# A conditioned decoder layer: convolution branch, attention heads, gated feed-forward

A Trainium2 kernel in Tile, and a series of changes to it. Each change is traced through the code, then its result is given.

The kernel runs one decoder layer on a 512 by 1024 input, with most operands split into a high and a low part that `mm3` multiplies in three matmuls. The opening broadcasts `c` through `cps` into `cb`, squares and turns the rows of `x`, forms the modulated pieces `u` and accumulates the first GLU blocks in eight PSUM banks. The body then runs convolution, attention heads, output projection and feed-forward, whose results leave through `last_out`. Tiles come from tagged pools, the largest being tag `"t"` with 44 slots. `in_order` and the tables of `given_order` fix the order on VectorE, ScalarE and GpSimd, SP and PE follow the code through `manual_schedule`, and semaphores follow from the traced reads and writes.

## The inputs

The reference program's inputs, by name, type and shape:

~~~text
x: float32 [1, 512, 1024]
c: float32 [1, 1024]
ada_w: float32 [1, 1024, 6144]
ada_b: float32 [1, 6144]
mix_pre_g: float32 [1, 1024]
mix_post_g: float32 [1, 1024]
w_in: float32 [1, 1024, 6152]
qk_conv_w: float32 [1, 4, 2048]
qk_conv_b: float32 [1, 2048]
igate_b: float32 [1, 4]
fgate_b: float32 [1, 4]
ml_norm_g: float32 [1, 1024]
cv_dw_w: float32 [1, 31, 1024]
cv_dw_b: float32 [1, 1024]
cv_ln_g: float32 [1, 1024]
cv_ln_b: float32 [1, 1024]
w_out: float32 [1, 2048, 1024]
ffn_pre_g: float32 [1, 1024]
ffn_post_g: float32 [1, 1024]
ffn_up: float32 [1, 1024, 5632]
ffn_conv_w: float32 [1, 3, 5632]
ffn_conv_b: float32 [1, 5632]
ffn_down: float32 [1, 2816, 1024]
~~~

## The kernel

This version passes the check below. Parts that the changes do not touch are left out, as marked.

~~~python
from contextlib import ExitStack, contextmanager
import numpy as np
import concourse.bass as bass
import concourse.tile as tile
from concourse import mybir
from concourse._compat import with_exitstack
from concourse.masks import make_identity
F32 = mybir.dt.float32
F32R = mybir.dt.float32r
BF16 = mybir.dt.bfloat16
AF = mybir.ActivationFunctionType
ALU = mybir.AluOpType
PSUM = bass.MemoryType.PSUM
P = 128
D = 1024
T = 512
KT = D // P
NT = T // P
H = 4
DH = 256
DFF = 2816
NF = DFF // P
CK = 31
LATER = 100000
EPS = 1e-6
SLOTS = 44
ADAS = 2
SIDE = 5
CVS = 4
WSLOTS = 20
RAWS = 2
VEC = {}
_n = 0
for _name, _w in [
    ("ada_b", 48), ("mix_pre_g", 8), ("mix_post_g", 8), ("ffn_pre_g", 8), ("ffn_post_g", 8),
    ("ml_norm_g", 8), ("cv_dw_b", 8), ("cv_ln_g", 8), ("cv_ln_b", 8), ("qk_conv_b", 16),
    ("ffn_conv_b", 44), ("qk_conv_w", 64), ("cv_dw_w", 248), ("ffn_conv_w", 132), ("gate_b", 32),
]:
    VEC[_name] = (_n, _n + _w)
    _n += _w
NVEC = _n
MIX = [*range(6), *range(8, 14), 6, 7, 14, 15]
@with_exitstack
def decoder_layer(ctx, tc, w_glu0, x, xT, c, adaT, vecs, w_glu, w_qko, w_v0, w_v, w_out, w_up, w_down, out):
    nc = tc.nc
    V, S, G, PE = nc.vector, nc.scalar, nc.gpsimd, nc.tensor
    const = ctx.enter_context(tc.tile_pool(name="const", bufs=1))
    slots = ctx.enter_context(tc.tile_pool(name="slots", bufs=SLOTS))
    wpool = ctx.enter_context(tc.tile_pool(name="wpool", bufs=WSLOTS))
    raws = ctx.enter_context(tc.tile_pool(name="raws", bufs=RAWS))
    upool = ctx.enter_context(tc.tile_pool(name="upool", bufs=1))
    dram = ctx.enter_context(tc.tile_pool(name="dram", bufs=1, space=bass.MemoryType.DRAM))
    adas = ctx.enter_context(tc.tile_pool(name="adas", bufs=ADAS))
    vpool = ctx.enter_context(tc.tile_pool(name="vpool", bufs=2))
    cvs = ctx.enter_context(tc.tile_pool(name="cvs", bufs=CVS))
    small = ctx.enter_context(tc.tile_pool(name="small", bufs=6))
    psum = ctx.enter_context(tc.tile_pool(name="psum", bufs=1, space=PSUM))
    @contextmanager
    def in_order():
        traced = nc.cur_bb.bb.instructions
        first = traced[-1]
        yield
        a = next(i for i in reversed(range(len(traced))) if traced[i] is first) + 1
        last = {}
        for ins in traced[a:]:
            if ins.engine in (V.engine, S.engine, G.engine):
                if ins.engine in last:
                    tc.add_manual_dep(ins, last[ins.engine].name, mybir.DependencyInfo(mybir.DependencyClass.NoSync, mybir.DependencyReason.DATA),
                                      reason="program order")
                last[ins.engine] = ins
    @contextmanager
    def given_order(table, heads_of):
        traced = nc.cur_bb.bb.instructions
        first = traced[-1]
        yield
        a = next(i for i in reversed(range(len(traced))) if traced[i] is first) + 1
        for eng, text in table.items():
            mine = [ins for ins in traced[a:] if ins.engine == eng.engine]
            runs = [[int(z) for z in t.split("-")] for t in text.split()]
            order = [k for r in runs for k in range(r[0], r[-1] + 1)]
            assert sorted(order) == list(range(len(mine)))
            for k, n in zip(order, order[1:]):
                tc.add_manual_dep(mine[n], mine[k].name, mybir.DependencyInfo(mybir.DependencyClass.NoSync, mybir.DependencyReason.DATA),
                                  reason="written order")
            if eng in heads_of:
                ahead = next(ins for ins in reversed(traced[:a]) if ins.engine == eng.engine)
                tc.add_manual_dep(mine[order[heads_of[eng]]], ahead.name, mybir.DependencyInfo(mybir.DependencyClass.NoSync, mybir.DependencyReason.DATA),
                                  reason="written order")
    def slot(name, dt=F32):
        return slots.tile([P, T], dt, tag="t", name=name)
    def mmbank(name):
        return psum.tile([P, T], F32, tag="mm", bufs=4, name=name)
    def atbank(name):
        return psum.tile([P, T], F32, tag="at", bufs=2, name=name)
    cspool = tc.tile_pool(name="cspool", bufs=1, space=PSUM)
    cps = cspool.__enter__().tile([P, D], F32, name="cps")
    cvpool = []
    def cvbank(name):
        return cvpool[0].tile([P, T], F32, tag="cv", name=name)
    ident = const.tile([P, P], F32, name="ident")
    make_identity(nc, ident)
    ones = const.tile([P, P], F32, name="ones")
    V.memset(ones, 1.0)
    tri = const.tile([P, P], F32, name="tri")
    G.affine_select(out=tri, in_=ones, pattern=[[1, P]], compare_op=ALU.is_ge, fill=0.0, base=0, channel_multiplier=-1)
    cmask = const.tile([P, P], F32, name="cmask")
    V.memset(cmask, 0.0)
    G.affine_select(out=cmask, in_=cmask, pattern=[[1, P]], compare_op=ALU.is_ge, fill=1e30, base=0, channel_multiplier=-1)
    zero = const.tile([P, 1], F32, name="zero")
    V.memset(zero, 0.0)
    mhalf = const.tile([P, NT], F32, name="mhalf")
    V.memset(mhalf, -0.5)
    vec = const.tile([P, NVEC], F32, name="vec")
    cb = const.tile([P, D], F32, name="cb")
    nc.sync.dma_start(cb[:1, :], c.rearrange("(a n) -> a n", a=1))
    xall = upool.tile([P, NT, D], F32, tag="ul", name="xall")
    xn = [[xall[:, tt, hf * T : (hf + 1) * T] for hf in range(2)] for tt in range(NT)]
    for tt in range(NT):
        (nc.scalar if tt % 2 else nc.sync).dma_start(xall[:, tt, :], x[tt * P : (tt + 1) * P, :])
    FIRST = VEC["mix_pre_g"][1]
    def vcol(name, i):
        a = VEC[name][0] + i
        return vec[:, a : a + 1]
    def vcols(name, i, n):
        a = VEC[name][0] + i
        return vec[:, a : a + n]
    for hf in range(2):
        PE.matmul(cps[:, hf * T : (hf + 1) * T], ones[:1, :], cb[:1, hf * T : (hf + 1) * T], start=True, stop=True)
    first_silu = const.tile([P, 1], F32, name="first_silu")
    S.activation(first_silu, zero, AF.Silu)
    mod = const.tile([P, 48], F32, name="mod")
    spare = []
    def ada_block(i, behind):
        if i % 6 < 4 and 24 <= i < 40:
            r = spare[0][:, 2 * (i % 6) : 2 * (i % 6) + 2, :].rearrange("p j t -> p (j t)")
        else:
            r = adas.tile([P, D], F32, tag="ada", name=f"ada_{i}")
        nc.scalar.dma_start(r, adaT[i // 2][:, (i % 2) * D : (i % 2 + 1) * D])
        junk = small.tile([P, D], BF16, tag="junk", bufs=1, name=f"junk_{i}")
        t = V.scalar_tensor_tensor(out=junk, in0=r, scalar=1.0, in1=cb, op0=ALU.mult, op1=ALU.mult, accum_out=mod[:, i : i + 1])
        tc.add_manual_dep(t.ins, behind.ins.name, mybir.DependencyInfo(mybir.DependencyClass.NoSync, mybir.DependencyReason.DATA),
                          reason="order on VectorE")
    def ada_done(a, b):
        V.tensor_tensor(out=mod[:, a:b], in0=mod[:, a:b], in1=vcols("ada_b", a, b - a), op=ALU.add)
    def w_split(src, name, pool=None, tag="w", eng=None):
        n = src.shape[1]
        pool = pool or wpool
        hi = pool.tile([P, T], F32R, tag=tag, name=f"{name}h")
        lo = pool.tile([P, T], F32R, tag=tag, name=f"{name}l")
        S.activation(hi[:, :n], src, AF.Copy)
        (eng or G).tensor_tensor(out=lo[:, :n], in0=src, in1=hi[:, :n].bitcast(F32), op=ALU.subtract)
        return hi, lo
    def w_load(view, name, pool=None, tag="w"):
        n = view.shape[1]
        r = raws.tile([P, 2048], F32, tag="raw", name=name)
        nc.sync.dma_start(r[:, :n], view)
        return [w_split(r[:, a : min(a + T, n)], f"{name}_{a}", pool, tag) for a in range(0, n, T)]
    def blk(pieces, b):
        hi, lo = pieces[b // 4]
        a = (b % 4) * P
        return hi[:, a : a + P], lo[:, a : a + P]
    def mm3(ps, a, b, start, stop):
        PE.matmul(ps, a[0], b[0], start=start, stop=False)
        PE.matmul(ps, a[0], b[1], start=False, stop=False)
        PE.matmul(ps, a[1], b[0], start=False, stop=stop)
    def colsum(acc, n, name):
        ps = atbank(name)
        for i in range(n // P):
            PE.matmul(ps[:, i : i + 1], acc[:, i * P : (i + 1) * P], ones[:, :1], start=True, stop=True)
        return ps
    def bcast(col, n, name, bank=atbank):
        ps = bank(name)
        for i in range(n // P):
            PE.matmul(ps[:, i * P : (i + 1) * P], col[:, i : i + 1].to_broadcast([P, P]), ident, start=True, stop=True)
        return ps
    def rms_bcast(ps, n, scale, name, bank=atbank):
        m = n // P
        t = small.tile([P, NT], F32, tag="rt", name=f"{name}_t")
        V.tensor_scalar(out=t[:, :m], in0=ps[:, :m], scalar1=scale, scalar2=EPS, op0=ALU.mult, op1=ALU.add)
        r = small.tile([P, NT], F32, tag="rr", name=f"{name}_r")
        G.tensor_tensor(out=r[:, :m], in0=t[:, :m], in1=mhalf[:, :m], op=ALU.pow)
        return bcast(r, n, f"{name}_b", bank)
    def rms_factor(acc, n, scale, name):
        return rms_bcast(colsum(acc, n, f"{name}_s"), n, scale, name)
    RD = float(D) ** 0.5
    first = []
    def first_load(k):
        r = raws.tile([P, 2048], F32, tag="raw", name=f"ada{k}")
        for i in range(2):
            nc.sync.dma_start(r[:, i * D : (i + 1) * D], adaT[k][:, i * D : (i + 1) * D])
        first.append(r)
    first_load(0)
    nc.scalar.dma_start(vec[:, :FIRST], vecs[:, :FIRST])
    opening = in_order()
    opening.__enter__()
    xjunks = [slot(f"xjunk{hf}") for hf in range(2)]
    TURNED = KT // 2
    def x_turn(tt, xs):
        dg = slot(f"dg{tt}")[:, :P]
        V.tensor_scalar(out=dg, in0=ident, scalar1=xs[:, 1:], scalar2=None, op0=ALU.mult)
        for j in range(TURNED):
            PE.matmul(xT_ps[j][:, tt * P : (tt + 1) * P], xn[tt][j // NT][:, j % NT * P : (j % NT + 1) * P], dg, start=True, stop=True)
        PE.matmul(rb_ps[:, tt * P : (tt + 1) * P], ones, dg, start=True, stop=True)
    part = {}
    def ada_sum(k, i):
        if i == 0:
            part[k] = small.tile([P, 2], F32, tag="adap", name=f"adap{k}")
        junk = small.tile([P, D], BF16, tag="junk", bufs=1, name=f"junk{k}_{i}")
        V.scalar_tensor_tensor(out=junk, in0=first[k][:, i * D : (i + 1) * D], scalar=1.0, in1=cb, op0=ALU.mult, op1=ALU.mult,
                               accum_out=part[k][:, i : i + 1])
    xT_ps = [mmbank(f"xT{j}") for j in range(TURNED)]
    rb_ps = atbank("rb")
    last = None
    for tt in range(NT):
        if tt == 2:
            bp1 = const.tile([P, KT], F32, name="bp1")
            V.tensor_scalar(out=bp1, in0=vcols("ada_b", 0, 2 * KT).rearrange("p (j two) -> p j two", two=2)[:, :, 0], scalar1=1.0, scalar2=None,
                            op0=ALU.add)
            g32 = const.tile([P, KT], F32, name="g32")
            V.tensor_scalar(out=g32, in0=vcols("mix_pre_g", 0, KT), scalar1=RD, scalar2=None, op0=ALU.mult)
        xsq = small.tile([P, 2], F32, tag="adap", name=f"xsq{tt}")
        S.activation(xjunks[0], xn[tt][0], AF.Square, accum_out=xsq[:, :1])
        V.scalar_tensor_tensor(out=xjunks[1], in0=xn[tt][1], scalar=1.0, in1=xn[tt][1], op0=ALU.mult, op1=ALU.mult, accum_out=xsq[:, 1:])
        if tt == 1:
            S.activation(cb, cps, AF.Silu)
            cspool.__exit__(None, None, None)
            cvpool.append(ctx.enter_context(tc.tile_pool(name="cvpool", bufs=2, space=PSUM)))
        if tt:
            x_turn(tt - 1, last)
        last = small.tile([P, 2], F32, tag="gsk", name=f"xs{tt}")
        V.tensor_scalar(out=last[:, :1], in0=xsq[:, :1], scalar1=xsq[:, 1:], scalar2=D * EPS, op0=ALU.add, op1=ALU.add)
        G.tensor_tensor(out=last[:, 1:], in0=last[:, :1], in1=mhalf[:, :1], op=ALU.pow)
    ada_sum(0, 0)
    x_turn(NT - 1, last)
    rb = slot("rb_s")
    ada_sum(0, 1)
    xr = [slot(f"xr{j}") for j in range(KT)]
    def x_out(j, eng):
        if eng is S:
            S.activation(xr[j], xT_ps[j], AF.Copy)
        else:
            V.tensor_copy(xr[j], xT_ps[j])
    def u_tiles(name):
        hi = upool.tile([P, KT, T], F32R, tag="uh", name=f"{name}h")
        lo = upool.tile([P, KT, T], F32R, tag="ul", name=f"{name}l")
        return hi, lo, [(hi[:, j, :], lo[:, j, :]) for j in range(KT)]
    _, _, u = u_tiles("u")
    def make_u(j, src, n, gs, sh, rb, hi, lo, name):
        t = slots.tile([P, T], F32, tag="t", name=f"{name}t")[:, :n]
        V.scalar_tensor_tensor(out=t, in0=src, scalar=gs, in1=rb, op0=ALU.mult, op1=ALU.mult)
        S.activation(hi, t, AF.Identity, bias=sh)
        V.scalar_tensor_tensor(out=lo, in0=t, scalar=sh, in1=hi.bitcast(F32), op0=ALU.add, op1=ALU.subtract)
# ... lines 253 to 255 left out
    def glu_weights(i):
        glu_w[i] = w_load(w_glu[i], f"wglu{i}")
    banks0 = [mmbank(f"glu{i}") if i < 4 else atbank(f"glu{i}") if i < 6 else cvbank(f"glu{i}") for i in range(G0)]
    def passes(wk, k, which):
        for a, b in ((0, 0), (1, 0), (0, 1)):
            for i in which:
                PE.matmul(banks0[i], blk(wk, i)[a], u[k][b], start=k == 0 and a == b, stop=False)
    for k in range(KT):
        wk = {}
        r = adas.tile([P, D], F32, tag="ada", name=f"wglu0_{k}")
        nc.sync.dma_start(r, w_glu0[k])
        if k == 0:
            w_hi = wpool.tile([P, T], F32R, tag="w", name="wglu0_0_1h")
# ... lines 269 to 271 left out
        if k == 6:
            nc.sync.dma_start(vec[:, FIRST:], vecs[:, FIRST:])
        if 2 <= k <= TURNED + 1:
            j = TURNED + k - 2
            nc.sync.dma_start(xr[j], xT[j - TURNED])
        gsk = small.tile([P, 2], F32, tag="gsk", name=f"gsk{k}")
        gs, sh = gsk[:, :1], gsk[:, 1:]
        V.tensor_scalar(out=gs, in0=part[k][:, :1], scalar1=bp1[:, k : k + 1], scalar2=g32[:, k : k + 1], op0=ALU.add, op1=ALU.mult)
        V.tensor_scalar(out=sh, in0=part[k][:, 1:], scalar1=vcol("ada_b", 2 * k + 1), scalar2=None, op0=ALU.add)
        hi, lo = u[k]
        if k == 0:
            w_lo = wpool.tile([P, T], F32R, tag="w", name="wglu0_0_1l")
            V.tensor_tensor(out=w_lo, in0=r[:, T:], in1=w_hi.bitcast(F32), op=ALU.subtract)
            wk[1] = w_hi, w_lo
            S.activation(hi, xT_ps[0], AF.Identity, scale=gs, bias=sh)
            S.activation(rb, rb_ps, AF.Copy)
            V.tensor_scalar(out=xr[0], in0=xT_ps[0], scalar1=gs, scalar2=sh, op0=ALU.mult, op1=ALU.add)
            V.tensor_tensor(out=lo, in0=xr[0], in1=hi.bitcast(F32), op=ALU.subtract)
            wk[0] = w_split(r[:, :T], "wglu0_0_0", eng=V)
            for j in range(1, TURNED):
                x_out(j, S)
            for i in range(2):
                ada_sum(1, i)
            passes(wk, k, (6, 7, 4, 5))
            passes(wk, k, range(4))
            continue
        if k >= TURNED:
            V.scalar_tensor_tensor(out=xr[k], in0=xr[k], scalar=gs, in1=rb, op0=ALU.mult, op1=ALU.mult)
        for b in range(2):
            wk[b] = w_split(r[:, b * T : (b + 1) * T], f"wglu0_{k}_{b}", eng=V)
        if k < TURNED:
            S.activation(hi, xr[k], AF.Identity, scale=gs, bias=sh)
            S.activation(xr[k], xr[k], AF.Identity, scale=gs, bias=sh)
        else:
            S.activation(hi, xr[k], AF.Identity, bias=sh)
        if k + 1 < KT:
            ada_sum(k + 1, 0)
        if k < TURNED:
            V.tensor_tensor(out=lo, in0=xr[k], in1=hi.bitcast(F32), op=ALU.subtract)
        else:
            last_u = V.scalar_tensor_tensor(out=lo, in0=xr[k], scalar=sh, in1=hi.bitcast(F32), op0=ALU.add, op1=ALU.subtract)
        if k + 1 < KT:
            ada_sum(k + 1, 1)
        if k < 4:
            passes(wk, k, range(G0))
# ... lines 317 to 320 left out
    body = given_order({
# ... lines 322 to 336 left out
        S: (
# ... lines 338 to 346 left out
            "419 438-439 420-425 457-460 426-427 429-430 476-479 440 431 441-444 480-482 454 483 445 491-493 455 494 448 446-447 495-496 450 449 452 456 451 497 "
            "453 461 498 510-511 464-465 512 462 513 466 514-515 467 463 516 484 517 470 468-469 472 518 471 474 473 519 475 520 485 521-523 487 486 488 524 489 "
            "499 525 490 526 500 527-528 501 504 529 502-503 505-506 508 507 530 509 531-807 813 810 814 818 808 811 819 823 809 812 824 828 815 829 816-817 "
            "820-822 825-827 830-832 835 833 836 834 837-839 843-844 848 840 849 841-842 845-847 850-859"
        ),
        G: (
            "0-5 36 6 37 7 38 8 39 9 41 10-13 42 14-15 43 16-17 44 18-23 40 24 45-46 25 47-50 26-35 68-74 51 75 54 53 55 76 52 77 56 78 57 79 58 61 97 60 62 59 98 "
            "63 99 64 100-103 65 104 67 80 66 81 94 105 82 106 95 83 96 107-109 84 110 87 86 85 88 111-112 89 123 90 124-125 91 126 93 113-114 92 127 115 128 116 "
            "129-130 120-122 131-132 117 119 118 133-138 142-149 139-141 151-154 150 158-166 155-157 167-197 202-205 210-211 198-201 212-217 206-209 218-307"
        ),
    }, {V: 5, S: 1})
    body.__enter__()
    for i, ps in enumerate(banks0):
        glu_ps[i // 2, i % 2] = ps
    def behind(op, other):
        tc.add_manual_dep(op.ins, other.ins.name, mybir.DependencyInfo(mybir.DependencyClass.NoSync, mybir.DependencyReason.DATA),
                          reason="order on VectorE")
    cvx = [None] * KT
    def glu_gate(i):
        t = slot(f"gt{i}")
        S.activation(t, glu_ps[i, 1], AF.Tanh, scale=0.5)
        V.scalar_tensor_tensor(out=t, in0=t, scalar=1.0, in1=glu_ps[i, 0], op0=ALU.add, op1=ALU.mult)
        cvx[i] = t
    def proj(ps, pieces, off):
        for k in range(KT):
            mm3(ps, blk(pieces, off + k), u[k], k == 0, k == KT - 1)
# ... lines 373 to 381 left out
    cvw = const.tile([P, CK * KT], F32, name="cvw")
    behind(V.tensor_scalar(out=cvw, in0=vcols("cv_dw_w", 0, CK * KT), scalar1=0.5, scalar2=None, op0=ALU.mult), last_u)
    vs = [None] * H
    SPLIT = (H - 1,)
    gz = const.tile([P, NT, 2 * H], F32, name="gz")
    GB = 2 * H
    def make_v(h):
        n = DH + (0 if h else GB)
        wv = []
        for q in range(0, KT, 4):
            r = raws.tile([P, 2048], F32, tag="raw", name=f"wv{h}_{q}")
            nc.sync.dma_start(r[:, : 4 * n], w_v[h - 1, q // 4] if h else w_v0[q // 4])
            if h:
                for i in range(2):
# ... lines 396 to 400 left out
        va = vpool.tile([P, 2 * T + 8], dt, tag="vh", name=f"v{h}").rearrange("p (c n) -> p c n", c=NT)
        V.tensor_copy(va[:, :, DH:], ones[:, None, :2].to_broadcast([P, NT, 2]))
        vs[h] = [va[:, cc, :] for cc in range(NT)]
        if h in SPLIT:
# ... lines 405 to 408 left out
        for tt, ps in enumerate(banks):
# ... lines 410 to 412 left out
            if h == 0:
                V.tensor_tensor(out=gz[:, tt, :], in0=ps[:, DH : DH + GB], in1=vcols("gate_b", 0, GB), op=ALU.add)
            S.activation(va[:, tt, :DH], ps[:, :DH], AF.Copy)
            if h in SPLIT:
# ... lines 417 to 419 left out
    def pair(z, hi, lo):
        S.activation(hi, z, AF.Copy)
        V.tensor_tensor(out=lo, in0=z, in1=hi.bitcast(F32), op=ALU.subtract)
        return hi, lo
    def conv4(ps, i, name):
# ... lines 425 to 427 left out
        for d in range(1, 4):
            last_conv4[0] = V.scalar_tensor_tensor(out=t[:, d:], in0=ps[:, : T - d], scalar=w(3 - d), in1=t[:, d:], op0=ALU.mult, op1=ALU.add)
        S.activation(t, t, AF.Silu)
        return t
    ghalf = const.tile([P, KT], F32, name="ghalf")
    behind(V.tensor_scalar(out=ghalf, in0=vcols("ml_norm_g", 0, KT), scalar1=0.5, scalar2=None, op0=ALU.mult), last_u)
    hy = [None] * (2 * KT)
    heads = {}
    last_conv4 = [None]
    CV_BEHIND = {(1, 0): 5, (1, 3): 6, (2, 1): 7}
    def head_load(h):
        pieces = []
        for part in range(3):
            pieces += w_load(w_qko[3 * h + part], f"wqko{h}_{part}")
        heads[h] = (pieces, [], [], [])
# ... lines 443 to 458 left out
    def attention(h):
# ... lines 460 to 476 left out
        ssq = small.tile([P, NT], F32, tag="ssq", name=f"ssq{h}")
        dm = small.tile([P, NT], F32, tag="dm", name=f"dm{h}")
        hn = [slot(f"hn{h}_{i}") for i in range(2)]
        for tt in range(NT):
# ... lines 481 to 490 left out
            junk = small.tile([P, DH], BF16, tag="junk2", bufs=2, name=f"junko{h}_{tt}")
# ... lines 492 to 497 left out
        fac = small.tile([P, NT], F32, tag="fac", name=f"fac{h}")
# ... lines 499 to 520 left out
    def g16(name):
        return const.tile([P, NT, H], F32, name=name)
# ... lines 523 to 533 left out
    OFF = [0, 512, 896, 1152]
    NS = [T - cc * P for cc in range(NT)]
    PLACE = [(0, 0), (1, 0), (2, 0), (1, 384)]
    def head_tiles(name, dt, three=None):
        three = three or [slots.tile([P, T], dt, tag="t", name=f"{name}{i}") for i in range(3)]
        return [three[s][:, a : a + n] for (s, a), n in zip(PLACE, NS)]
    E = [None] * H
    LOW = 32
    Ms = const.tile([P, T], F32R, name="Ms")
    V.memset(Ms.bitcast(F32), 0.0)
    rowsel = const.tile([P, H], F32R, name="rowsel")
# ... lines 545 to 587 left out
    RD = float(D) ** 0.5
    gains = const.tile([P, 4 * KT], F32, name="gains")
    rows_d = [dram.tile([D], F32, tag=f"row{i}", name=f"row_d{i}") for i in range(4)]
# ... lines 591 to 597 left out
    def row(i, make, name, queue=nc.scalar):
        rows = make(name) if make is not cvtile else [make(f"{name}r{hf}") for hf in range(2)]
        for hf, r in enumerate(rows):
            queue.dma_start(r, rows_d[i][hf * T : (hf + 1) * T].partition_broadcast(P))
        return rows
    def gain(i, first, g):
        V.scalar_tensor_tensor(out=gains[:, i * KT : (i + 1) * KT], in0=mod[:, first : first + KT], scalar=RD, in1=vcols(g, 0, KT),
                               op0=ALU.mult, op1=ALU.mult)
    x1_d = [[dram.tile([P, T], F32, tag=f"x1d{tt}_{hf}", name=f"x1d{tt}_{hf}") for hf in range(2)] for tt in range(NT)]
    def cvtile(name):
        return cvs.tile([P, T], F32, tag="cvs", name=name)
    def sq_sum(src, col, name):
        junk = small.tile([P, T], BF16, tag="junk", bufs=1, name=f"{name}junk")
        S.activation(junk, src, AF.Square, accum_out=col)
    def token_factor(sq, name):
        t = small.tile([P, 1], F32, tag="tt", name=f"{name}t")
        V.tensor_scalar(out=t, in0=sq[:, :1], scalar1=sq[:, 1:2], scalar2=D * EPS, op0=ALU.add, op1=ALU.add)
        r = small.tile([P, 1], F32, tag="tr", name=f"{name}r")
        G.tensor_tensor(out=r, in0=t, in1=mhalf[:, :1], op=ALU.pow)
        return r
    def tok(tt):
        return slice(tt * P, (tt + 1) * P)
    KA = 8
    sc2 = mod[:, 24:40].rearrange("p (j two) -> p j two", two=2)
    msq = const.tile([P, 2 * NT], F32, name="msq")
    def wo_rows(hf, g):
        return w_load(w_out[hf, g], f"wo{hf}_{g}")
    mixa = [mmbank(f"mixa{tt}") for tt in range(NT)]
    def mix_first(n):
        if n % 4 == 0:
            wo[0] = wo_rows(0, n // 4)
        k = MIX[n]
        for tt, ps in enumerate(mixa):
            mm3(ps, (hy[k][0][:, tok(tt)], hy[k][1][:, tok(tt)]), wo[0][n % 4], n == 0, n == 2 * KT - 1)
    ys = [None] * KT
    ysum = const.tile([P, T], F32, name="ysum")
    ysq = const.tile([P, T], F32, name="ysq")
    last_tap = [None]
    def cv_block(j, behind=None):
# ... lines 637 to 641 left out
        for d in range(1, SIDE + 1):
            t = cvs.tile([P, T], F32, tag="cvs", name=f"cs{j}_{d}")
# ... lines 644 to 650 left out
        for d in range(SIDE + 1, CK):
            last_tap[0] = V.scalar_tensor_tensor(out=cp[:, d:], in0=cvx[j][:, : T - d], scalar=w(CK - 1 - d), in1=cp[:, d:], op0=ALU.mult, op1=ALU.add)
            if behind is not None:
                tc.add_manual_dep(last_tap[0].ins, behind.ins.name, mybir.DependencyInfo(mybir.DependencyClass.NoSync, mybir.DependencyReason.DATA),
# ... lines 655 to 683 left out
    def norm_sums():
        yr.append(colsum(ysq, T, "ry_s"))
# ... lines 686 to 749 left out
    spare.append(upool.tile([P, KT, T], F32, tag="ul", name="spare"))
# ... lines 751 to 759 left out
    wide1 = vpool.tile([P, 2 * T + 8], F32, tag="vh", name="g1r")
# ... lines 761 to 777 left out
    HT = T // 2
    u2h = upool.tile([P, 2, KT, HT], F32R, tag="uh", name="u2h")
    u2l = upool.tile([P, 2, KT, HT], F32R, tag="ul", name="u2l")
    uns = {}
    def chain_sums(tt):
        ps = banks[tt]
        sq_sum(ps, msq[:, 2 * tt + 1 : 2 * tt + 2], f"mixb{tt}")
        un = adas.tile([P, D], F32, tag="ada", name=f"un{tt}")
# ... lines 786 to 788 left out
    def chain_x(tt, r):
        xsq = small.tile([P, 2], F32, tag="xsq", name=f"xsq{tt}")
# ... lines 791 to 796 left out
    def chain_u(tt, r):
        for hf, un in enumerate(uns[tt]):
            V.scalar_tensor_tensor(out=un, in0=un, scalar=r, in1=sh2r[hf], op0=ALU.mult, op1=ALU.add)
    turned = {}
    def turn_tile(tt):
        turned[tt] = [atbank(f"xT{tt}_{hf}") for hf in range(2)]
        for tp, un in zip(turned[tt], uns[tt]):
            for i in range(NT):
                PE.transpose(tp[:, i * P : (i + 1) * P], un[:, i * P : (i + 1) * P], ident)
# ... lines 806 to 812 left out
    def mix_last(tt, a, b):
        for n_, k in enumerate(MIX[KA:]):
            if a <= n_ < b:
                mm3(banks[tt], (hy[k][0][:, tok(tt)], hy[k][1][:, tok(tt)]), wo[n_], False, n_ == 2 * KT - KA - 1)
    def raw_up(i):
        r = raws.tile([P, 2048], F32, tag="raw", name=f"wup{i}")
        nc.sync.dma_start(r, w_up[i])
        up_w[i] = []
        return r
    def up_split(i, r, pool, tag):
        q = len(up_w[i])
        up_w[i].append(w_split(r[:, q * T : (q + 1) * T], f"wup{i}_{q * T}", pool, tag, V))
    NE = 3
    early = []
    def up_half(th, i, only=None):
        for half, ps in enumerate(early[i]):
            if only not in (None, half):
                continue
            for k in range(KT):
                mm3(ps[:, th * HT : (th + 1) * HT], blk(up_w[i], half * KT + k), (u2h[:, th, k, :], u2l[:, th, k, :]), k == 0, k == KT - 1)
# ... lines 833 to 884 left out
    def halves(z):
        return z.rearrange("p (h t) -> p h t", h=2)
# ... lines 887 to 893 left out
    NM = NF // 2
    g2_d = [dram.tile([P, 3 * HT], F32, tag=f"g2d{m}", name=f"g2d{m}") for m in range(NM)]
    t2_d = [dram.tile([P, T], F32, tag=f"t2d{m}", name=f"t2d{m}") for m in range(NM)]
    pairs = []
    turn, held, newest = [], [False], []
    def behind_turn(op):
        if held[0]:
            tc.add_manual_dep(op.ins, turn[-1].ins.name, mybir.DependencyInfo(mybir.DependencyClass.NoSync, mybir.DependencyReason.DATA),
                              reason="order on VectorE")
    def split(src, hi, lo):
        S.activation(hi, src, AF.Copy)
        newest[:] = [V.tensor_tensor(out=lo, in0=src, in1=hi.bitcast(F32), op=ALU.subtract)]
        behind_turn(newest[0])
# ... lines 907 to 914 left out
    def form_highs(m, F):
        pairs.append([(slot(f"fh{m}_{n}", F32R), slot(f"fl{m}_{n}", F32R)) for n in range(2)])
        for (hi, _), z in zip(pairs[m], (F[:, :T], ysum)):
            S.activation(hi, z, AF.Copy)
        nc.scalar.dma_start(g2_d[m][:, :T], F[:, T : 2 * T])
        nc.scalar.dma_start(g2_d[m][:, T:], ysq[:, (m % 2) * HT : (m % 2 + 1) * HT])
    def form_lows(m, F):
        for (hi, lo), z in zip(pairs[m], (F[:, :T], ysum)):
            V.tensor_tensor(out=lo, in0=z, in1=hi.bitcast(F32), op=ALU.subtract)
    def form_parts(m, F):
        form_highs(m, F)
        form_lows(m, F)
    SUNITS = tuple(range(8, NF, 2))
    SPILLED = 4
    ORDER = [*range(SPILLED, NM), *range(SPILLED)]
    own_d = [dram.tile([P, 4 * T], F32, tag=f"own{m}", name=f"own{m}") for m in range(SPILLED)]
    B11, B21, B12, B22 = ([(u2h[:, th, kh * NT + k, :], u2l[:, th, kh * NT + k, :]) for k in range(NT)] for th, kh in ((0, 0), (0, 1), (1, 0), (1, 1)))
    tforms = {n: [] for n in ("t1", "t2", "t3", "t4")}
    def flat(z):
        return z.rearrange("p k t -> p (k t)")
# ... lines 935 to 950 left out
    def up_load(i, order):
        if not up_raw:
            up_raw.extend(raws.tile([P, 2048], F32, tag="raw", name=f"wups{n}") for n in range(2))
        for q in order:
            nc.sync.dma_start(quarter(up_raw[i % 2], q), quarter(w_up[i], q))
    def quarter(r, b):
        return r[:, b * T : (b + 1) * T]
    def added_split(src, name):
        hi, lo = (wpool.tile([P, T], F32R, tag="w", name=f"{name}{n}") for n in "hl")
        S.activation(hi, src, AF.Copy)
        S.activation(lo, src, AF.Copy, scale=-1.0)
        G.dma_start(lo, src, accum_op=ALU.add)
        return hi, lo
    def form_product(ps, w, b, start, stop):
        for k in range(NT):
            a = tuple(z[:, k * P : (k + 1) * P] for z in w)
            for n, (x, y) in enumerate(((a[0], b[k][0]), (a[0], b[k][1]), (a[1], b[k][0]))):
                PE.matmul(ps, x, y, start=start and k == 0 and n == 0, stop=stop and k == NT - 1 and n == 2, skip_group_check=True)
    sforms = {}
    def first_products(i):
        X, Z, W = mmbank(f"upx{i}"), mmbank(f"upz{i}"), atbank(f"upw{i}")
# ... lines 972 to 985 left out
    def last_products_up(X, Z, w):
        form_product(X[:, :HT], w["p2"], B21, False, True)
        form_product(X[:, HT:], w["p3"], B22, False, True)
        form_product(Z[:, :HT], w["p4"], tforms["t4"], False, True)
    def plain_half(ps, pieces, off):
        for k in range(KT):
            mm3(halves(ps), blk(pieces, off + k), (u2h[:, :, k, :], u2l[:, :, k, :]), k == 0, k == KT - 1)
        return ps
    def plain_unit(i):
# ... lines 995 to 998 left out
        else:
            r = raws.tile([P, 2048], F32, tag="raw", name=f"wup{i}")
# ... lines 1001 to 1004 left out
    def unit_out(i, a, g, F):
        S.activation(g, g, AF.Silu)
        V.tensor_tensor(out=F[:, (i % 2) * T : (i % 2 + 1) * T], in0=a, in1=g, op=ALU.mult)
    def ada_fetch(i):
        r = adas.tile([P, D], F32, tag="ada", name=f"ada_{i}")
        nc.scalar.dma_start(r, adaT[i // 2][:, (i % 2) * D : (i % 2 + 1) * D])
        return r
    def ada_add(i, r):
        junk = small.tile([P, D], BF16, tag="junk", bufs=1, name=f"junk_{i}")
        V.scalar_tensor_tensor(out=junk, in0=r, scalar=1.0, in1=cb, op0=ALU.mult, op1=ALU.mult, accum_out=mod[:, i : i + 1])
    def own_out(m):
        for n, pair in enumerate(pairs[m]):
            for e, z in enumerate(pair):
                nc.scalar.dma_start(own_d[m][:, (2 * n + e) * T : (2 * n + e + 1) * T], z.bitcast(F32))
    g2 = []
    MS = SUNITS[0] // 2
    Fs = {}
    def open_F(m):
        Fs[m] = vpool.tile([P, 2 * T + 8], F32, tag="vh", name=f"F{m}")
    w_down = [w_down[m] for m in ORDER]
    loaded = {}
    def wd_raw(m, n):
        return raws.tile([P, 2048], F32, tag="raw", name=f"wd{n}_{m}") if m == 2 or (m - 3) % 4 < 2 else more[:, m % 2, :]
    def parts(r, names):
        out = {}
        for name, b in names:
            hi, lo = wpool.tile([P, T], F32R, tag="w", name=f"{name}h"), wpool.tile([P, T], F32R, tag="w", name=f"{name}l")
# ... lines 1032 to 1043 left out
    def forms1(m):
        t3, b11, b12, b22 = loaded[m]
        V.tensor_tensor(out=t3, in0=b22, in1=b12, op=ALU.subtract)
        V.tensor_tensor(out=b12, in0=b12, in1=b11, op=ALU.subtract)
        V.tensor_tensor(out=b22, in0=b22, in1=b12, op=ALU.subtract)
    def part_b(m):
        w1[m] = {"b1": added_split(loaded[m][1], f"b1_{m}")}
# ... lines 1051 to 1059 left out
    def reload(m):
        again[m] = [(slot(f"fh{m}_{n}b", F32R), slot(f"fl{m}_{n}b", F32R)) for n in range(2)]
        for n, pair in enumerate(again[m]):
            for e, z in enumerate(pair):
                nc.sync.dma_start(z.bitcast(F32), own_d[m][:, (2 * n + e) * T : (2 * n + e + 1) * T])
    M1 = NM - 2
    M2 = NM - 3
    fsq = const.tile([P, 2 * NT], F32, name="fsq")
    def load_g2(m):
        nc.sync.dma_start(kept[:, m % 5, :], g2_d[ORDER[m]])
    def part(form, q):
        return tuple(z[:, q * P : (q + 1) * P] for z in form)
    def halves_of(pair):
        return [tuple(z[:, h * HT : (h + 1) * HT] for z in pair) for h in range(2)]
    def prod1(m, which):
        (a11, s3), (s1, s2) = (halves_of(z) for z in (pairs[ORDER[m]] if m < NM - SPILLED else again[ORDER[m]]))
        ps, form, w = {"p1": (p1, a11, "b1"), "p5": (p5, s1, "t1"), "p7": (p7, s3, "t3"), "p6": (p6, s2, "t2")}[which]
        for q in range(2):
            mm3(ps[q], part(form, q), w1[m][w], m == 0, m == NM - 1)
    def load2(m):
        r = wd_raw(m + NM, 2)
        loaded[m] = [quarter(r, b) for b in range(3)]
        nc.sync.dma_start(r[:, :T], w_down[m][:, :T])
        nc.sync.dma_start(r[:, 2 * T : 3 * T], t2_d[m])
        nc.sync.dma_start(r[:, T : 2 * T], w_down[m][:, 3 * T :])
    def forms_g2(m):
        r = kept[:, m % 5, :]
        h, l, s = slot(f"g2h{m}", F32R), slot(f"g2l{m}", F32R), slot(f"s4{m}", F32R)
        split(r[:, :T], h, l)
        split(r[:, T:], s[:, :HT], s[:, HT:])
        return [(h[:, :HT], l[:, :HT]), (h[:, HT:], l[:, HT:]), (s[:, :HT], s[:, HT:])]
    G2A = 3
    def forms2(m):
        r = loaded[m]
        behind_turn(V.tensor_tensor(out=r[2], in0=r[0], in1=r[2], op=ALU.subtract))
    def parts2(m, a=0, b=3):
        return parts(loaded[m], [(f"b2_{m}", 0), (f"b4_{m}", 1), (f"t4_{m}", 2)][a:b])
    def opening_products(m):
        for which in ("p1", "p5", "p7", "p6"):
            if m == 1 and which == "p7":
                prod1(0, "p6")
            if m or which != "p6":
                prod1(m, which)
# ... lines 1103 to 1118 left out
    def places(i):
        return [quarter(up_raw[i % 2], q) for q in range(4)]
    def weight_form(i, name, z, how=w_split):
        sforms.setdefault(i, {})[name] = how(z, f"wup{i}_{name}")
    def value_part(i, n):
        return added_split(places(i)[n], f"wup{i}_{n}")
    with in_order():
# ... lines 1126 to 1139 left out
        for m in range(MS, NM):
# ... lines 1141 to 1172 left out
            if m == NM - 2:
                send_rows(3 * KT, KT)
                early_raw = adas.tile([P, D], F32, tag="ada", name="wd1_0")
                load1(0, [slot("wd1_0t"), early_raw[:, :T], early_raw[:, T:], slot("wd1_0b")])
            if m == NM - 1:
                wide = adas.tile([P, D], F32, tag="ada", name="g2r")
# ... lines 1179 to 1200 left out
            X, Z, _ = banks
# ... lines 1202 to 1216 left out
        more = upool.tile([P, 2, 2048], F32, tag="uh", name="wdmore")
        kept = upool.tile([P, 5, 3 * HT], F32, tag="ul", name="g2kept")
# ... lines 1219 to 1290 left out
    def prod2(m, which, q):
        a12, a22, s4 = g2[m]
        ps, form, w = {"p2": (p1, a12, "b2"), "p3": (p5, s4, "b4"), "p4": (p7, a22, "t4")}[which]
        a, b = part(form, q), w2[m][w]
        for i, (x, y) in enumerate(((a[0], b[0]), (a[0], b[1]), (a[1], b[0]))):
            PE.matmul(ps[q], x, y, start=False, stop=m == NM - 1 and i == 2, skip_group_check=True)
    for q in range(2):
        sq_sum(sp5[q], fsq[:, 2 * (2 + q) + 1 : 2 * (2 + q) + 2], f"c22_{q}")
# ... lines 1299 to 1301 left out
    for m in range(NM):
        held[0] = True
        if m >= G2A:
            g2[m] = forms_g2(m)
        if m > 1:
            forms2(m)
            w2[m] = parts2(m) if m < M2 else parts2(m, 2, 3) | parts2(m, 0, 2)
        for tt in {1: (0, 1), 2: (2,), 3: (3,)}.get(m, ()):
            xrs.append([cvtile(f"xr{tt}_{hf}") if tt < 2 else slot(f"xr{tt}_{hf}") for hf in range(2)])
            for hf in range(2):
                nc.sync.dma_start(xrs[tt][hf], x1_d[tt][hf])
        if m + 3 < NM:
            load2(m + 3)
        if m + 5 < NM:
            load_g2(m + 5)
        if 0 < m < M2:
            for which in ("p2", "p3", "p4"):
                for n in (0, 1) if m == 1 else (m,):
                    for q in range(2):
                        prod2(n, which, q)
    def last_products(tt):
        for which in ("p2", "p3") if tt < 2 else ("p4",):
            for m in range(M2, NM):
                prod2(m, which, tt % 2)
    def last(tt, hf):
        if tt >= 2:
            return p7[tt % 2] if hf == 0 else sp5[tt % 2]
        return (p5 if hf else p1)[tt]
    def last_square(tt, hf):
        sq_sum(last(tt, hf), fsq[:, 2 * tt + hf : 2 * tt + hf + 1], f"dn{tt}_{hf}")
    scaled = {(2 + q, 1): sp5[q] for q in range(2)}
    def last_scale(tt, hf):
        scaled[tt, hf] = m = slot(f"fo{tt}_{hf}")
        V.tensor_tensor(out=m, in0=last(tt, hf), in1=g2r[hf], op=ALU.mult)
    def last_factor(tt):
        return token_factor(fsq[:, 2 * tt : 2 * tt + 2], f"ro{tt}")
    def last_out(tt, r, hf):
        m = scaled[tt, hf]
        V.scalar_tensor_tensor(out=m, in0=m, scalar=r, in1=xrs[tt][hf], op0=ALU.mult, op1=ALU.add)
        (nc.scalar if hf and tt == 1 else nc.sync).dma_start(out[tok(tt), hf * T : (hf + 1) * T], m)
    with in_order():
        last_products(2)
        last_products(3)
# ... lines 1345 to 1371 left out
def _layout(i):
# ... lines 1373 to 1375 left out
    def cols(w, n0):
        return w[:, n0 : n0 + P].reshape(-1, P, P).transpose(1, 0, 2)
    def tiles(w, starts, per):
        blocks = [cols(w, s).reshape(P, -1) for s in starts]
        return c_(np.stack([np.concatenate(blocks[a : a + per], 1) for a in range(0, len(blocks), per)]))
    vec = lambda v: v.reshape(-1, P).T
    taps = lambda w: np.concatenate([vec(r) for r in w], 1)
    gate_b = np.concatenate([f("igate_b")[0], f("fgate_b")[0]])
    ada_order = [b * KT + j for j in range(KT) for b in (1, 0)] + [2 * KT + j for j in range(KT)]
    ada_order += [b * KT + j for j in range(KT) for b in (4, 3)] + [5 * KT + j for j in range(KT)]
    adaT = f("ada_w")[0].T.reshape(48, P, D)[ada_order]
    vecs = {
        "ada_b": vec(f("ada_b")[0])[:, ada_order],
        "gate_b": np.broadcast_to(np.tile(gate_b, NT), (P, NT * 2 * H)),
        "qk_conv_w": taps(f("qk_conv_w")[0]), "cv_dw_w": taps(f("cv_dw_w")[0]), "ffn_conv_w": taps(f("ffn_conv_w")[0]),
    }
    vw = lambda w: c_(w.reshape(2, 4, P, -1).transpose(0, 2, 1, 3).reshape(2, P, -1))
    parts = [vecs[n] if n in vecs else vec(f(n)[0]) for n in VEC]
    qko = [(base + h * DH + e * P) for h in range(H) for base in (0, D, 3 * D) for e in range(2)]
    a0 = 4 * D + 2 * H
    wo = f("w_out")[0]
    return {
        "w_glu0": c_(np.stack([cols(w_in, a0 + b * D + j * P) for j in range(4) for b in range(2)]).transpose(2, 1, 0, 3).reshape(KT, P, 8 * P)),
        "x": c_(f("x")[0]),
        "xT": c_(f("x")[0].T.reshape(KT, P, T)[KT // 2 :]),
        "c": c_(f("c")[0]),
        "adaT": c_(adaT.reshape(24, 2, P, D).transpose(0, 2, 1, 3).reshape(24, P, 2 * D)),
        "vecs": c_(np.concatenate(parts, 1)),
        "w_glu": tiles(w_in, [a0 + b * D + j * P for j in range(KT) for b in range(2)], 2),
        "w_qko": tiles(w_in, qko, 2),
        "w_v0": vw(np.concatenate([w_in[:, 2 * D : 2 * D + DH], w_in[:, 4 * D : a0]], 1)),
        "w_v": c_(np.stack([vw(w_in[:, 2 * D + h * DH : 2 * D + (h + 1) * DH]) for h in range(1, H)])),
        "w_out": c_(wo.reshape(2 * KT, P, 2, T)[MIX].reshape(4, NT, P, 2, T).transpose(3, 0, 2, 1, 4).reshape(2, 4, P, 4 * T)),
        "w_up": tiles(f("ffn_up")[0], [b * DFF + j * P for j in range(NF) for b in range(2)], 2),
        "w_down": c_(f("ffn_down")[0].reshape(NF // 2, 2, P, 2, T).transpose(0, 2, 1, 3, 4).reshape(NF // 2, P, 4, T)[:, :, [2, 0, 1, 3]]
                     .reshape(NF // 2, P, 2 * D)),
    }
def kernel(**inputs):
# ... lines 1414 to 1417 left out
    for name, a in _layout(inputs).items():
        arrays[f"in_{name}"] = a
        args.append(nc.dram_tensor(f"in_{name}", a.shape, mybir.dt.from_np(a.dtype), kind="ExternalInput").ap())
    out = nc.dram_tensor("out", (T, D), F32, kind="ExternalOutput").ap()
    with tile.TileContext(nc, schedule_with_timeline_sim=True) as tc:
        with tc.manual_schedule(engines={mybir.EngineType.SP, mybir.EngineType.PE}):
            decoder_layer(tc, *args, out)
    r = run_bass_kernel_spmd(nc, [arrays], core_ids=[0])
    got = r.results[0]["out"]
    return got.reshape(1, T, D)
~~~

## The check

Each version is built for the chip and then run in the instruction-level simulator with its race detector on. The run must end, and the outputs must be finite and agree with the reference within bounds. A version can fail by a data race (a PSUM bank conflict among them), a semaphore race, a deadlock, NaN or inf, wrong values, a read of memory that it has not written, or a refusal by the build. The simulator fills memory that was never written with NaN and refuses most reads of bytes that still belong to an earlier tile. Tile gives a tile its slot at its first write; tiles of one tag take their slots in the order in which the code first writes them, while other ready work may be reordered; a deadlock over slots is found when the kernel is built.

## Change 1, to the kernel above

~~~diff
--- before.py
+++ after.py
@@ -112,11 +112,13 @@
     V.memset(mhalf, -0.5)
     vec = const.tile([P, NVEC], F32, name="vec")
     cb = const.tile([P, D], F32, name="cb")
-    nc.sync.dma_start(cb[:1, :], c.rearrange("(a n) -> a n", a=1))
-    xall = upool.tile([P, NT, D], F32, tag="ul", name="xall")
-    xn = [[xall[:, tt, hf * T : (hf + 1) * T] for hf in range(2)] for tt in range(NT)]
+    crow = slots.tile([P, T], F32, tag="t", name="crow"), slots.tile([P, T], F32, tag="t", name="crow")
+    for hf in range(2):
+        nc.sync.dma_start(crow[hf][:1, :], c[hf * T : (hf + 1) * T].rearrange("(a n) -> a n", a=1))
+    xn = [[slot(f"xn{tt}_{hf}") for hf in range(2)] for tt in range(NT)]
     for tt in range(NT):
-        (nc.scalar if tt % 2 else nc.sync).dma_start(xall[:, tt, :], x[tt * P : (tt + 1) * P, :])
+        for hf in range(2):
+            (nc.scalar if hf else nc.sync).dma_start(xn[tt][hf], x[tt * P : (tt + 1) * P, hf * T : (hf + 1) * T])
     FIRST = VEC["mix_pre_g"][1]
     def vcol(name, i):
         a = VEC[name][0] + i
@@ -125,7 +127,7 @@
         a = VEC[name][0] + i
         return vec[:, a : a + n]
     for hf in range(2):
-        PE.matmul(cps[:, hf * T : (hf + 1) * T], ones[:1, :], cb[:1, hf * T : (hf + 1) * T], start=True, stop=True)
+        PE.matmul(cps[:, hf * T : (hf + 1) * T], ones[:1, :], crow[hf][:1, :], start=True, stop=True)
     first_silu = const.tile([P, 1], F32, name="first_silu")
     S.activation(first_silu, zero, AF.Silu)
     mod = const.tile([P, 48], F32, name="mod")
@@ -347,7 +349,7 @@
             "419 438-439 420-425 457-460 426-427 429-430 476-479 440 431 441-444 480-482 454 483 445 491-493 455 494 448 446-447 495-496 450 449 452 456 451 497 "
             "453 461 498 510-511 464-465 512 462 513 466 514-515 467 463 516 484 517 470 468-469 472 518 471 474 473 519 475 520 485 521-523 487 486 488 524 489 "
             "499 525 490 526 500 527-528 501 504 529 502-503 505-506 508 507 530 509 531-807 813 810 814 818 808 811 819 823 809 812 824 828 815 829 816-817 "
-            "820-822 825-827 830-832 835 833 836 834 837-839 843-844 848 840 849 841-842 845-847 850-859"
+            "820-822 825-827 830-832 835 833 836 834 837-839 843-844 848 840 849 841-842 845-847 850-862"
         ),
         G: (
             "0-5 36 6 37 7 38 8 39 9 41 10-13 42 14-15 43 16-17 44 18-23 40 24 45-46 25 47-50 26-35 68-74 51 75 54 53 55 76 52 77 56 78 57 79 58 61 97 60 62 59 98 "
@@ -1306,7 +1308,8 @@
         if m > 1:
             forms2(m)
             w2[m] = parts2(m) if m < M2 else parts2(m, 2, 3) | parts2(m, 0, 2)
-        for tt in {1: (0, 1), 2: (2,), 3: (3,)}.get(m, ()):
+        if M2 - NT <= m < M2:
+            tt = m - M2 + NT
             xrs.append([cvtile(f"xr{tt}_{hf}") if tt < 2 else slot(f"xr{tt}_{hf}") for hf in range(2)])
             for hf in range(2):
                 nc.sync.dma_start(xrs[tt][hf], x1_d[tt][hf])
@@ -1338,7 +1341,7 @@
     def last_out(tt, r, hf):
         m = scaled[tt, hf]
         V.scalar_tensor_tensor(out=m, in0=m, scalar=r, in1=xrs[tt][hf], op0=ALU.mult, op1=ALU.add)
-        (nc.scalar if hf and tt == 1 else nc.sync).dma_start(out[tok(tt), hf * T : (hf + 1) * T], m)
+        (nc.scalar if hf else nc.sync).dma_start(out[tok(tt), hf * T : (hf + 1) * T], m)
     with in_order():
         last_products(2)
         last_products(3)
~~~

This change stages `c` in two `crow` tiles that the `cps` matmuls read, stages `x` in `xn` slots, loads `xrs` at later `m`, and sends more output from ScalarE's queue. Two things are to be checked: whether the `S` table ending in `850-862` matches the traced instruction count, and whether tag `"t"` slots come free in first-write order for `crow`, `xn` and the retimed `xrs`.

`assert sorted(order) == list(range(len(mine)))` holds each table to its engine's instruction count, DMAs issued there included. The old `S` list ended at 859, for 860. `last_out` stores a 128 by 512 block, so eight calls fill the output; `hf and tt == 1` sent one from `nc.scalar`, `hf` alone sends four. That gives 863, indices 0 to 862. The calls follow the `m` loop, so the new stores lie in the ascending tail, and the extra `x` loads precede the body.

The opening first-writes two `crow`, eight `xn`, two `xjunk`, four `dg`, `rb_s` and eight `xr` tiles: 25 of 44 slots, so none waits. Both `crow` rows are loaded before the `cps` matmuls read them.

With `M2` = 8, `xrs` loads fall at `m` = 4 to 7: four `cvs` tiles, then four `"t"` tiles behind `g2[6]` and `g2[7]`, whose `kept` rows SP fetched five iterations earlier. Eight `forms_g2` calls and four `xr` tiles need 28 slots, under 44, so none of them waits for another. The loop calls neither `prod1` nor `own_out`, the last readers of `pairs` and `again`, and `prod2` reads `g2[0]` to `g2[2]` at `m` = 1 and 2, so those older tiles go free ahead of these loads. `last_out` reads them after the loop.

Verdict: it passes the check.

Result: the version passed the check.

## Change 2, to the kernel above

~~~diff
--- before.py
+++ after.py
@@ -32,7 +32,7 @@
 VEC = {}
 _n = 0
 for _name, _w in [
-    ("ada_b", 48), ("mix_pre_g", 8), ("mix_post_g", 8), ("ffn_pre_g", 8), ("ffn_post_g", 8),
+    ("c_col", 8), ("ada_b", 48), ("mix_pre_g", 8), ("mix_post_g", 8), ("ffn_pre_g", 8), ("ffn_post_g", 8),
     ("ml_norm_g", 8), ("cv_dw_b", 8), ("cv_ln_g", 8), ("cv_ln_b", 8), ("qk_conv_b", 16),
     ("ffn_conv_b", 44), ("qk_conv_w", 64), ("cv_dw_w", 248), ("ffn_conv_w", 132), ("gate_b", 32),
 ]:
@@ -112,12 +112,16 @@
     V.memset(mhalf, -0.5)
     vec = const.tile([P, NVEC], F32, name="vec")
     cb = const.tile([P, D], F32, name="cb")
+    FIRST = VEC["mix_pre_g"][1]
+    nc.scalar.dma_start(vec[:, :FIRST], vecs[:, :FIRST])
     nc.sync.dma_start(cb[:1, :], c.rearrange("(a n) -> a n", a=1))
     xall = upool.tile([P, NT, D], F32, tag="ul", name="xall")
     xn = [[xall[:, tt, hf * T : (hf + 1) * T] for hf in range(2)] for tt in range(NT)]
-    for tt in range(NT):
+    for tt in range(2):
+        for hf in range(2):
+            (nc.scalar if hf else nc.sync).dma_start(xn[tt][hf], x[tt * P : (tt + 1) * P, hf * T : (hf + 1) * T])
+    for tt in range(2, NT):
         (nc.scalar if tt % 2 else nc.sync).dma_start(xall[:, tt, :], x[tt * P : (tt + 1) * P, :])
-    FIRST = VEC["mix_pre_g"][1]
     def vcol(name, i):
         a = VEC[name][0] + i
         return vec[:, a : a + 1]
@@ -128,6 +132,8 @@
         PE.matmul(cps[:, hf * T : (hf + 1) * T], ones[:1, :], cb[:1, hf * T : (hf + 1) * T], start=True, stop=True)
     first_silu = const.tile([P, 1], F32, name="first_silu")
     S.activation(first_silu, zero, AF.Silu)
+    scol = const.tile([P, KT], F32, name="scol")
+    S.activation(scol, vcols("c_col", 0, KT), AF.Silu)
     mod = const.tile([P, 48], F32, name="mod")
     spare = []
     def ada_block(i, behind):
@@ -203,7 +209,7 @@
         PE.matmul(rb_ps[:, tt * P : (tt + 1) * P], ones, dg, start=True, stop=True)
     part = {}
     def ada_sum(k, i):
-        if i == 0:
+        if k not in part:
             part[k] = small.tile([P, 2], F32, tag="adap", name=f"adap{k}")
         junk = small.tile([P, D], BF16, tag="junk", bufs=1, name=f"junk{k}_{i}")
         V.scalar_tensor_tensor(out=junk, in0=first[k][:, i * D : (i + 1) * D], scalar=1.0, in1=cb, op0=ALU.mult, op1=ALU.mult,
@@ -227,10 +233,13 @@
             cvpool.append(ctx.enter_context(tc.tile_pool(name="cvpool", bufs=2, space=PSUM)))
         if tt:
             x_turn(tt - 1, last)
+        if tt == NT - 1:
+            scale_ps = cvbank("scale0")[:, :1]
+            for k in range(KT):
+                PE.matmul(scale_ps, first[0][:, k * P : (k + 1) * P], scol[:, k : k + 1], start=k == 0, stop=k == KT - 1)
         last = small.tile([P, 2], F32, tag="gsk", name=f"xs{tt}")
         V.tensor_scalar(out=last[:, :1], in0=xsq[:, :1], scalar1=xsq[:, 1:], scalar2=D * EPS, op0=ALU.add, op1=ALU.add)
         G.tensor_tensor(out=last[:, 1:], in0=last[:, :1], in1=mhalf[:, :1], op=ALU.pow)
-    ada_sum(0, 0)
     x_turn(NT - 1, last)
     rb = slot("rb_s")
     ada_sum(0, 1)
@@ -276,7 +285,7 @@
             nc.sync.dma_start(xr[j], xT[j - TURNED])
         gsk = small.tile([P, 2], F32, tag="gsk", name=f"gsk{k}")
         gs, sh = gsk[:, :1], gsk[:, 1:]
-        V.tensor_scalar(out=gs, in0=part[k][:, :1], scalar1=bp1[:, k : k + 1], scalar2=g32[:, k : k + 1], op0=ALU.add, op1=ALU.mult)
+        V.tensor_scalar(out=gs, in0=part[k][:, :1] if k else scale_ps, scalar1=bp1[:, k : k + 1], scalar2=g32[:, k : k + 1], op0=ALU.add, op1=ALU.mult)
         V.tensor_scalar(out=sh, in0=part[k][:, 1:], scalar1=vcol("ada_b", 2 * k + 1), scalar2=None, op0=ALU.add)
         hi, lo = u[k]
         if k == 0:
@@ -1384,8 +1393,9 @@
     ada_order = [b * KT + j for j in range(KT) for b in (1, 0)] + [2 * KT + j for j in range(KT)]
     ada_order += [b * KT + j for j in range(KT) for b in (4, 3)] + [5 * KT + j for j in range(KT)]
     adaT = f("ada_w")[0].T.reshape(48, P, D)[ada_order]
+    adaT[0] = adaT[0].reshape(P, KT, P).transpose(2, 1, 0).reshape(P, D)
     vecs = {
-        "ada_b": vec(f("ada_b")[0])[:, ada_order],
+        "c_col": vec(f("c")[0]), "ada_b": vec(f("ada_b")[0])[:, ada_order],
         "gate_b": np.broadcast_to(np.tile(gate_b, NT), (P, NT * 2 * H)),
         "qk_conv_w": taps(f("qk_conv_w")[0]), "cv_dw_w": taps(f("cv_dw_w")[0]), "ffn_conv_w": taps(f("ffn_conv_w")[0]),
     }
~~~

This change computes the first scale column by matmuls of a rearranged `adaT[0]` with `scol` into `scale_ps`, adds `c_col` and an early `vec` load, and splits two `x` loads. Two things are to be checked: whether `first[0]` and `scol` pair the same input index on each partition for every `k`, and whether `scale_ps` is read before its `"cv"` bank passes to a later `cvbank` tile.

`vec(f("c")[0])` puts `c[k * 128 + p]` at partition p, column k, and `scol` is its SiLU. `adaT[0].reshape(P, KT, P).transpose(2, 1, 0)` moves weight (m, k * 128 + p) to partition p, column k * 128 + m. The Trainium skill's page "TensorE: Matmul & The Clock Gate" gives a matmul as `lhsT.T @ rhs`, so step k adds the sum over p of weight (m, k * 128 + p) times that SiLU value. Eight steps cover all 1024 inputs. The early `vec` load precedes `scol` in the code and covers columns 0 to 63, `c_col` being 0 to 7.

Tag `"cv"` has two banks. `scale0` takes one at `tt` = 3, `glu6` the other, and `glu7` needs the first back. The last reader of `scale_ps` is `gs` at k = 0. `hi` at k = 0 uses `gs`, and the `passes` that first write `glu7` read `hi`, so the bank is free by then without a cycle.

`ada_sum(0, 1)` creates `part[0]` through `if k not in part`; `sh` reads only column 1 of it, and `gs` takes `scale_ps` instead.

Verdict: it passes the check.

Result: the version passed the check.

## Change 3, on top of change 2

~~~diff
--- before.py
+++ after.py
@@ -112,8 +112,6 @@
     V.memset(mhalf, -0.5)
     vec = const.tile([P, NVEC], F32, name="vec")
     cb = const.tile([P, D], F32, name="cb")
-    FIRST = VEC["mix_pre_g"][1]
-    nc.scalar.dma_start(vec[:, :FIRST], vecs[:, :FIRST])
     nc.sync.dma_start(cb[:1, :], c.rearrange("(a n) -> a n", a=1))
     xall = upool.tile([P, NT, D], F32, tag="ul", name="xall")
     xn = [[xall[:, tt, hf * T : (hf + 1) * T] for hf in range(2)] for tt in range(NT)]
@@ -122,6 +120,7 @@
             (nc.scalar if hf else nc.sync).dma_start(xn[tt][hf], x[tt * P : (tt + 1) * P, hf * T : (hf + 1) * T])
     for tt in range(2, NT):
         (nc.scalar if tt % 2 else nc.sync).dma_start(xall[:, tt, :], x[tt * P : (tt + 1) * P, :])
+    FIRST = VEC["mix_pre_g"][1]
     def vcol(name, i):
         a = VEC[name][0] + i
         return vec[:, a : a + 1]
~~~

This change removes the early load of `vec[:, :FIRST]` and moves the `FIRST` assignment below the `x` loads, keeping the load after `first_load(0)`. Two things are to be checked: whether the `c_col` columns of `vec` are written before the activation into `scol` reads them, and whether `FIRST` is bound before every statement that uses it.

`c_col` stands first in `VEC`, at columns 0 to 7 of `vec`, and `S.activation(scol, vcols("c_col", 0, KT), AF.Silu)` reads all eight on every partition. That line stands right after the one that writes `first_silu`. The load that still covers these columns, `nc.scalar.dma_start(vec[:, :FIRST], vecs[:, :FIRST])`, stands after `first_load(0)`, further down the code. The other load, at `k == 6`, starts at `FIRST` = 8 + 48 + 8 = 64.

Dependencies are taken in traced order. With the activation traced first, the load is a later write to the same bytes and is held behind the read, instead of the read being held behind the load. `scol` is thus computed from columns of `vec` that nothing has filled. A chip would take the SiLU of leftover bytes and carry it through `scale_ps` into `gs`.

`FIRST` is now assigned after the `x` loads and first used by the load after `first_load(0)`; `vcol` and `vcols` index through `VEC`. Every use finds it bound, so tracing succeeds and the read of `vec` is the fault.

Verdict: it reads memory that it has not written, or goes out of bounds.

Result: the version read memory that it had not written, or went out of bounds.

~~~text
RuntimeError: Attempt to read data for sbuf tensor vec_111 (id: 12) accessed memory that's uninitialized
~~~

## Change 4, on top of change 1

~~~diff
--- before.py
+++ after.py
@@ -69,7 +69,7 @@
                                       reason="program order")
                 last[ins.engine] = ins
     @contextmanager
-    def given_order(table, heads_of):
+    def given_order(table):
         traced = nc.cur_bb.bb.instructions
         first = traced[-1]
         yield
@@ -81,10 +81,6 @@
             assert sorted(order) == list(range(len(mine)))
             for k, n in zip(order, order[1:]):
                 tc.add_manual_dep(mine[n], mine[k].name, mybir.DependencyInfo(mybir.DependencyClass.NoSync, mybir.DependencyReason.DATA),
-                                  reason="written order")
-            if eng in heads_of:
-                ahead = next(ins for ins in reversed(traced[:a]) if ins.engine == eng.engine)
-                tc.add_manual_dep(mine[order[heads_of[eng]]], ahead.name, mybir.DependencyInfo(mybir.DependencyClass.NoSync, mybir.DependencyReason.DATA),
                                   reason="written order")
     def slot(name, dt=F32):
         return slots.tile([P, T], dt, tag="t", name=name)
@@ -203,13 +199,6 @@
         for j in range(TURNED):
             PE.matmul(xT_ps[j][:, tt * P : (tt + 1) * P], xn[tt][j // NT][:, j % NT * P : (j % NT + 1) * P], dg, start=True, stop=True)
         PE.matmul(rb_ps[:, tt * P : (tt + 1) * P], ones, dg, start=True, stop=True)
-    part = {}
-    def ada_sum(k, i):
-        if i == 0:
-            part[k] = small.tile([P, 2], F32, tag="adap", name=f"adap{k}")
-        junk = small.tile([P, D], BF16, tag="junk", bufs=1, name=f"junk{k}_{i}")
-        V.scalar_tensor_tensor(out=junk, in0=first[k][:, i * D : (i + 1) * D], scalar=1.0, in1=cb, op0=ALU.mult, op1=ALU.mult,
-                               accum_out=part[k][:, i : i + 1])
     xT_ps = [mmbank(f"xT{j}") for j in range(TURNED)]
     rb_ps = atbank("rb")
     last = None
@@ -232,10 +221,17 @@
         last = small.tile([P, 2], F32, tag="gsk", name=f"xs{tt}")
         V.tensor_scalar(out=last[:, :1], in0=xsq[:, :1], scalar1=xsq[:, 1:], scalar2=D * EPS, op0=ALU.add, op1=ALU.add)
         G.tensor_tensor(out=last[:, 1:], in0=last[:, :1], in1=mhalf[:, :1], op=ALU.pow)
-    ada_sum(0, 0)
     x_turn(NT - 1, last)
     rb = slot("rb_s")
-    ada_sum(0, 1)
+    part = {}
+    def ada_sum(k, i):
+        if i == 0:
+            part[k] = small.tile([P, 2], F32, tag="adap", name=f"adap{k}")
+        junk = small.tile([P, D], BF16, tag="junk", bufs=1, name=f"junk{k}_{i}")
+        V.scalar_tensor_tensor(out=junk, in0=first[k][:, i * D : (i + 1) * D], scalar=1.0, in1=cb, op0=ALU.mult, op1=ALU.mult,
+                               accum_out=part[k][:, i : i + 1])
+    for i in range(2):
+        ada_sum(0, i)
     xr = [slot(f"xr{j}") for j in range(KT)]
     def x_out(j, eng):
         if eng is S:
@@ -356,7 +352,7 @@
             "63 99 64 100-103 65 104 67 80 66 81 94 105 82 106 95 83 96 107-109 84 110 87 86 85 88 111-112 89 123 90 124-125 91 126 93 113-114 92 127 115 128 116 "
             "129-130 120-122 131-132 117 119 118 133-138 142-149 139-141 151-154 150 158-166 155-157 167-197 202-205 210-211 198-201 212-217 206-209 218-307"
         ),
-    }, {V: 5, S: 1})
+    })
     body.__enter__()
     for i, ps in enumerate(banks0):
         glu_ps[i // 2, i % 2] = ps
~~~

This change removes `heads_of` and its edges from `given_order`, and defines `ada_sum` and makes both its `k = 0` calls after `x_turn(NT - 1, last)`. Two things are to be checked: whether body instructions on VectorE and ScalarE can be scheduled without those edges and without a slot deadlock, and whether both columns of `part[0]` are written before `gs` and `sh` read them.

The removed edges carry `DependencyClass.NoSync`: they place one VectorE and one ScalarE instruction of the body behind the opening and add no semaphore. Reads and writes of shared tiles keep their traced dependencies. The chains from `zip(order, order[1:])` remain for every listed engine, and GpSimd never had a head edge.

Slots of one tag go out in code order, and opening tiles stand before body tiles. An opening tile therefore never waits for a slot that a body tile took early, so the opening can always finish. Inside the body the engine orders and tag orders are those of the version it starts from, so they close no new circle of waits. No circle is added, and the parameter `heads_of` leaves both the definition and the call.

`for i in range(2)` calls `ada_sum(0, i)`: i = 0 creates `part[0]` and fills column 0, i = 1 fills column 1. Both read `first[0]`, loaded by `first_load(0)`, and `cb`, written at `tt == 1`. `gs` and `sh` at k = 0 follow on VectorE under `in_order` and read columns 0 and 1.

Verdict: it passes the check.

Result: the version passed the check.

## Change 5, on top of change 2

~~~diff
--- before.py
+++ after.py
@@ -196,7 +196,6 @@
             nc.sync.dma_start(r[:, i * D : (i + 1) * D], adaT[k][:, i * D : (i + 1) * D])
         first.append(r)
     first_load(0)
-    nc.scalar.dma_start(vec[:, :FIRST], vecs[:, :FIRST])
     opening = in_order()
     opening.__enter__()
     xjunks = [slot(f"xjunk{hf}") for hf in range(2)]
~~~

This change deletes the load of `vec[:, :FIRST]` that follows `first_load(0)`, leaving the one issued before the load of `cb`. Two things are to be checked: whether the remaining loads write every column of `vec` before `scol`, `bp1`, `g32` and `sh` read it, and whether the instruction that `in_order` takes from `traced[-1]` still marks the start of the opening.

With `c_col` in front, `FIRST` = 8 + 48 + 8 = 64. The load issued before the load of `cb` writes columns 0 to 63 from `vecs`, and the load at `k == 6` writes 64 to 655, which completes the 656 columns. `scol` reads columns 0 to 7, `bp1` reads within `ada_b` at 8 to 23, `g32` reads `mix_pre_g` at 56 to 63, and `sh` reads column 8 + 2k + 1, at most 23. All four lie below 64. The early load is traced ahead of each of them, so each gets a read-after-write dependency on it. The deleted line wrote the same columns again from the same source, so no value is lost.

`first = traced[-1]` is now the second sync DMA of `first_load(0)` instead of the deleted ScalarE DMA. `in_order` looks that object up again and chains only what follows it. What follows begins with the square at `tt` = 0 in both cases, so the chains on VectorE, ScalarE and GpSimd are the same, and the deleted DMA was a member of none.

Verdict: it passes the check.

Result: the version passed the check.

## Change 6, to the kernel above

~~~diff
--- before.py
+++ after.py
@@ -81,10 +81,6 @@
             assert sorted(order) == list(range(len(mine)))
             for k, n in zip(order, order[1:]):
                 tc.add_manual_dep(mine[n], mine[k].name, mybir.DependencyInfo(mybir.DependencyClass.NoSync, mybir.DependencyReason.DATA),
-                                  reason="written order")
-            if eng in heads_of:
-                ahead = next(ins for ins in reversed(traced[:a]) if ins.engine == eng.engine)
-                tc.add_manual_dep(mine[order[heads_of[eng]]], ahead.name, mybir.DependencyInfo(mybir.DependencyClass.NoSync, mybir.DependencyReason.DATA),
                                   reason="written order")
     def slot(name, dt=F32):
         return slots.tile([P, T], dt, tag="t", name=name)
~~~

This change deletes from `given_order` the block that tied one listed instruction per engine in `heads_of` to the last earlier instruction on that engine. Two things are to be checked: whether the signature of `given_order` still agrees with the call that passes `{V: 5, S: 1}`, and whether VectorE and ScalarE body instructions can be scheduled without those edges and without a slot deadlock.

The definition still reads `def given_order(table, heads_of):` and the call still passes the table and `{V: 5, S: 1}`. Two parameters meet two arguments; the second is simply unused. `a` and `traced`, which the deleted block shared, still serve `mine`, and the assert on `order` is untouched.

The deleted edges were `NoSync` edges from one listed VectorE and one ScalarE instruction to the last earlier instruction of that engine. They set order in the schedule and carried no semaphore, so every read and write of a shared tile keeps its own dependency. An instruction of the body may now be placed among those of the opening once its inputs are ready.

That cannot lock slots. Tiles of a tag are first written in code order, so all opening tiles of a tag get slots before any body tile of it, and the opening never waits on the body. Once it is done, the body meets the same full per-engine chains from `zip(order, order[1:])`, the same SP and PE program order and the same tag order, hence no new circle of waits.

Verdict: it passes the check.

Result: the version passed the check.
